# A change to a kernel

A Trainium2 kernel in Tile for eight cores. Each change is traced through the code before it is run; then its result is given, and at the end why.

## The inputs

From the reference program:

~~~python
D_MODEL = 2048
BATCH = 1
SEQ = 256
DEPTH = 1
D_FF = 5632
POOL_WINDOWS = (2, 4, 8, 16)
POOL_GROUPS = 4
POOL_GROUP_DIM = 256
POOL_WIDTH = POOL_GROUPS * POOL_GROUP_DIM
N_HEADS = 16
N_KV_GROUPS = 4
HEADS_PER_GROUP = N_HEADS // N_KV_GROUPS
HEAD_DIM = 128
Q_WIDTH = N_HEADS * HEAD_DIM
KV_WIDTH = N_KV_GROUPS * HEAD_DIM
CMP_BLOCK = 32
CMP_STRIDE = 16
CMP_HIDDEN = 256
SEL_BLOCK = 64
SEL_TOPK = 16
WINDOW = 512
NSA_Q_BLOCK = 64
N_NSA_BRANCHES = 3
FORCE_BONUS = 1000.0
IN_WIDTH = POOL_WIDTH + Q_WIDTH + 6 * KV_WIDTH + N_NSA_BRANCHES * N_HEADS + 2 * D_MODEL
RMS_EPS = 1e-6
kernel_name = 'hybrid_pool_nsa_macaron_block'
_drawn_inputs = setup_float32
def setup_float32(seed: int = 0) -> dict:
    key = jax.random.key(0)
    k = jax.random.split(key, 23)
    L = DEPTH
    f32 = jnp.float32
    def w(kk, shape, fan_in):
        return jax.random.normal(kk, shape, f32) * (fan_in ** -0.5)
    def gain(kk, shape):
        return 1.0 + 0.02 * jax.random.normal(kk, shape, f32)
    return {
        'x': jax.random.normal(k[0], (BATCH, SEQ, D_MODEL), f32),
        'ffn1_norm': gain(k[1], (L, D_MODEL)),
        'ffn1_w_gate': w(k[2], (L, D_MODEL, D_FF), D_MODEL),
        'ffn1_w_up': w(k[3], (L, D_MODEL, D_FF), D_MODEL),
        'ffn1_w_down': w(k[4], (L, D_FF, D_MODEL), D_FF),
        'mix_norm': gain(k[5], (L, D_MODEL)),
        'w_in': w(k[6], (L, D_MODEL, IN_WIDTH), D_MODEL),
        'pool_w': w(k[7], (L, POOL_GROUPS, POOL_GROUP_DIM, POOL_GROUP_DIM), POOL_GROUP_DIM),
        'pool_scale': gain(k[8], (L, POOL_WIDTH)),
        'cmp_pe_k': 0.1 * jax.random.normal(k[9], (L, CMP_BLOCK, HEAD_DIM), f32),
        'cmp_pe_v': 0.1 * jax.random.normal(k[10], (L, CMP_BLOCK, HEAD_DIM), f32),
        'cmp_k_w1': w(k[11], (L, CMP_BLOCK * HEAD_DIM, CMP_HIDDEN), CMP_BLOCK * HEAD_DIM),
        'cmp_k_w2': w(k[12], (L, CMP_HIDDEN, HEAD_DIM), CMP_HIDDEN),
        'cmp_v_w1': w(k[13], (L, CMP_BLOCK * HEAD_DIM, CMP_HIDDEN), CMP_BLOCK * HEAD_DIM),
        'cmp_v_w2': w(k[14], (L, CMP_HIDDEN, HEAD_DIM), CMP_HIDDEN),
        'w_pool_up': w(k[15], (L, POOL_WIDTH, D_MODEL), POOL_WIDTH),
        'w_nsa_up': w(k[16], (L, Q_WIDTH, D_MODEL), Q_WIDTH),
        'w_out': w(k[17], (L, D_MODEL, D_MODEL), D_MODEL),
        'ffn2_norm': gain(k[18], (L, D_MODEL)),
        'ffn2_w_gate': w(k[19], (L, D_MODEL, D_FF), D_MODEL),
        'ffn2_w_up': w(k[20], (L, D_MODEL, D_FF), D_MODEL),
        'ffn2_w_down': w(k[21], (L, D_FF, D_MODEL), D_FF),
        'final_norm': gain(k[22], (D_MODEL,)),
    }
def setup_float32(seed=0):
    import zlib
    import numpy as np
    out = dict(_drawn_inputs(seed))
    spreads = {}
    factors = {'ffn1_norm': 6.281,
     'mix_norm': 5.638,
     'pool_scale': 20.992,
     'cmp_pe_k': 111.962,
     'cmp_pe_v': 109.109,
     'ffn2_norm': 24.939,
     'final_norm': 22.712}
    for name, (base, spread) in spreads.items():
        noise = np.random.default_rng([zlib.crc32(name.encode()), seed]).standard_normal(out[name].shape)
        drawn = base * np.exp(spread * noise) if base else spread * noise
        out[name] = __import__('jax').numpy.asarray(drawn.astype(out[name].dtype))
    for name, factor in factors.items():
        out[name] = (out[name] * factor).astype(out[name].dtype)
    return out
def setup_inputs():
    return {k: jnp.asarray(v).astype(jnp.bfloat16) for k, v in setup_float32(0).items()}
~~~

## The kernel

This version passes the check below. Parts that the changes do not touch are left out, as marked.

~~~python
import ml_dtypes
import numpy as np
from concourse import bass, mybir
from concourse.replica_groups import get_cc_xor_peer_info, get_hbm_peer
BF = mybir.dt.bfloat16
F32 = mybir.dt.float32
ALU = mybir.AluOpType
AF = mybir.ActivationFunctionType
AX = mybir.AxisListType
ET = mybir.EngineType
D = 2048
KT = 16
FF = 704
NEG = -1e30
SCALE = 128 ** -0.5
EPS = 1e-6
WINS = (2, 4, 8, 16)
def input_shard_spec():
    r = ("core_a", "core_b", "hbm")
    return {
        "ffn1_w_gate": (None, None, r),
        "ffn1_w_up": (None, None, r),
# ... lines 23 to 58 left out
def kernel(tc, ins, outs):
    nc = tc.nc
    V, S, P, T = nc.vector, nc.scalar, nc.gpsimd, nc.tensor
# ... lines 62 to 69 left out
    with contextlib.ExitStack() as st:
        wp = st.enter_context(tc.sbuf_pool(name="wp", bufs=1))
        sp = st.enter_context(tc.sbuf_pool(name="sp", bufs=1))
        pp = st.enter_context(tc.psum_pool(name="pp", bufs=6))
        pq = st.enter_context(tc.psum_pool(name="pq", bufs=2))
        st.enter_context(tc.manual_schedule())
        def sb(shape, dt, name, tag=None):
            return sp.tile(shape, dt, name=name, tag=tag or name)
        def bank(name, dt=F32):
            return pp.tile([128, 512 if dt == F32 else 1024], dt, name=name, tag="ps")
        def small(name, dt=F32):
            return pq.tile([128, 512 if dt == F32 else 1024], dt, name=name, tag="sm")
        def mm(o, l, r, start, stop):
            return T.matmul(o, l, r, start=start, stop=stop, skip_group_check=True)
        H = (0, 1)
        bufA = [sb([128, 8, 384], BF, f"bufA_{h}") for h in H]
        bufB = [sb([128, 8, 258], BF, f"bufB_{h}") for h in H]
        kvr = [sb([128, 8, 128], BF, f"kvr_{h}") for h in H]
        ppr = [sb([128, 2, 32], F32, f"ppr_{h}") for h in H]
        def view(t, n):
            v = t[:].rearrange("p r f -> p (r f)")[:, :8 * n]
            return v.rearrange("p (r f) -> p r f", r=8)
        rs1 = [view(t, 256) for t in bufA]
        hr1 = [view(t, 258) for t in bufB]
        brc = [view(t, 384) for t in bufA]
        mrc = [view(t, 256) for t in bufB]
        hr2 = [view(t, 258) for t in bufA]
        rs2 = [view(t, 256) for t in bufB]
        frc = [view(t, 258) for t in bufA]
        shared = [t[:] for g in (bufA, bufB, kvr, ppr) for t in g]
        loads = []
        def after(i, j):
            tc.add_manual_dep(
                i.ins, j.ins.name,
                mybir.DependencyInfo(mybir.DependencyClass.Sync, mybir.DependencyReason.DATA),
                reason="load order",
            )
        gate = []
        def load(dst, src, window=3):
            i = nc.sync.dma_start(out=dst, in_=src)
            if gate:
                after(i, gate.pop())
            if len(loads) >= window:
                after(i, loads[-window])
            loads.append(i)
            return i
        const = sb([128, 417], BF, "const")
        xt = sb([128, 2, D], BF, "xt")
        g1r = sb([KT, 128], BF, "g1r")
        nc.scalar.dma_start(out=const[:], in_=const_d[:, :])
        nc.scalar.dma_start(out=g1r[:], in_=ins["ffn1_norm"][0].rearrange("(k p) -> k p", p=128))
        xv = ins["x"][0].rearrange("(h p) d -> p h d", p=128)
        def load_x(c):
            load(xt[:, :, 512 * c:512 * c + 512], xv[:, :, 512 * c:512 * c + 512])
        def load_gu(wg, wu, nm, tags, between=None):
            tiles = []
            for c in range(4):
                t = wp.tile([128, 4, 2 * FF], BF, name=f"{nm}_{c}", tag=tags[c])
                for a in range(2):
                    if between and (c, a) != (3, 1):
                        between(2 * c + a)
                    r = slice(512 * c + 256 * a, 512 * c + 256 * a + 256)
                    load(t[:, 2 * a:2 * a + 2, :FF], wg[0, r, :].rearrange("(k p) n -> p k n", p=128))
                    load(t[:, 2 * a:2 * a + 2, FF:], wu[0, r, :].rearrange("(k p) n -> p k n", p=128))
                tiles.append(t)
            return tiles
        def load_down(wd, nm, tags):
            tiles = []
            for c in range(3):
                t = wp.tile([128, 2, D], BF, name=f"{nm}_{c}", tag=tags[c])
                for a in range(2):
                    r = 256 * c + 128 * a
                    n = 128 if r < 640 else 64
                    load(t[:n, a, :1024], wd[0, r:r + n, :1024])
                    load(t[:n, a, 1024:], wd[0, r:r + n, 1024:])
                    tiles.append(t[:, a])
            return tiles
        gu1 = load_gu(ins["ffn1_w_gate"], ins["ffn1_w_up"], "gu1", ["ga", "gb", "gc", "gd"], lambda i: load_x({0: 0, 1: 1, 3: 2, 5: 3}[i]) if i in (0, 1, 3, 5) else None)
        xs = sb([128, 2, 256], BF, "xs")
        nc.sync.dma_start(out=xs[:], in_=xv[:, :, bass.ds(256 * pid, 256)])
# ... lines 150 to 163 left out
        w1 = wp.tile([128, KT, 512], BF, name="w1", tag="w1")
        wtm = wp.tile([128, KT, 304], BF, name="wtm", tag="wtm")
        w2 = [wp.tile([128, KT, 256], BF, name=f"w2_{i}", tag=("ga", "gb")[i]) for i in range(2)]
        win = ins["w_in"][0]
        def load_in(dst, c0, off, n, kk):
            if True:
                src = win[1024 * kk:1024 * kk + 1024, bass.ds(off, n)] if not isinstance(off, int) else \
                    win[1024 * kk:1024 * kk + 1024, off:off + n]
                load(dst[:, 8 * kk:8 * kk + 8, c0:c0 + n], src.rearrange("(k p) n -> p k n", p=128))
# ... lines 173 to 178 left out
        def loads_1():
            load_in(w1, 0, 1024 + 256 * pid, 256, 1)
            load_in(wtm, 0, off_b, 256, 0)
        cw1 = [wp.tile([128, KT, 256], BF, name=f"cw1_{i}", tag=("gc", "gd")[i]) for i in range(2)]
        cw2 = wp.tile([128, 2, 2, 128], BF, name="cw2", tag="cw2")
        pw = wp.tile([128, 2, 128], BF, name="pw", tag="pw")
        wpu = wp.tile([128, 8, 256], BF, name="wpu", tag="wd_2")
        wnu = wp.tile([128, KT, 256], BF, name="wnu", tag="wd_0")
        wo = wp.tile([128, KT, 256], BF, name="wo", tag="wd_1")
        def loads_2():
# ... lines 189 to 191 left out
            for i in range(2):
                for k in H:
                    load_in(w2[i], 0, 6192 + 2048 * i + 256 * pid, 256, k)
            for i, nm in enumerate(("k", "v")):
                for a in range(2):
                    load(cw1[i][:, 8 * a:8 * a + 8], ins[f"cmp_{nm}_w1"][0, 1024 * a:1024 * a + 1024].rearrange("(k p) n -> p k n", p=128))
# ... lines 198 to 209 left out
        one = const[:, 416:417]
        identf = sb([128, 128], F32, "identf")
        V.tensor_copy(out=identf[:], in_=ident)
        onesf = sb([128, 128], F32, "onesf")
        V.memset(onesf[:], 1.0)
        mhalf = sb([128, 1], F32, "mhalf")
        V.memset(mhalf[:], -0.5)
        def tofloat(src, n, name):
            t = sb([128, n], F32, name)
            V.tensor_copy(out=t[:], in_=src)
            return t
        hid1 = sb([128, 6, 256], BF, "hid1", tag="hid")
        P.memset(hid1[64:128, 5, :], 0.0)
        P.memset(wd1[5][64:128, :], 0.0)
        cc = st.enter_context(
            tc.collective(replica_groups=[list(range(8))], shared_outs=shared, sems=20)
        )
        sems = iter(cc.sems)
        def bcast(dst, src, **kw):
            s = next(sems)
            inc = cc.remote_dma_broadcast_einops(dst.bitcast(F32), src.bitcast(F32), remote_sem=s, **kw)
            cc.wait_inc(s, inc, acquire=[dst])
        mark = sb([128, 512], BF, "mark")
        def sent():
            return P.memset(mark[:], 0.0)
        def allgather(dst, src):
            bcast(dst, src, repeat="R p f -> S p R f")
        def alltoall(dst, src):
            bcast(dst, src, rearrange="R p S f -> S p R f")
        def pair(dst, src):
            s = next(sems)
            for arm in tc.SwitchCoreId([ET.Pool], n=128):
                peer = get_hbm_peer(arm.pa)
                d = dst[:, arm.logical % 2]
                cc.remote_dma_fused([
                    bass.RemoteDMATransfer(dma_engine_mask=m, srcs=[src], dsts=[bass.Dst(d, rid=rid, pnc=pnc, write_sem=s.sem)])
                    for m, rid, pnc in ((0x00FF, arm.pa.rid, arm.pa.pnc), (0xFF00, peer.peer_routing_id, peer.peer_pid))
                ])
            cc.wait_inc(s, 16, acquire=[dst[:]])
        def quad_exchange(dst, src):
            s = next(sems)
            for arm in tc.SwitchCoreId([ET.Pool], n=128):
                ln = arm.logical % 4
                todo = []
                for x in range(4):
# ... lines 255 to 272 left out
            cc.wait_inc(s, 16, acquire=[dst[:]])
        def rms_cols(ssq, name):
            a = sb([128, 1], F32, name + "_a")
            V.tensor_scalar(out=a[:], in0=ssq, scalar1=1.0 / D, scalar2=EPS, op0=ALU.mult, op1=ALU.add)
            b = sb([128, 1], F32, name + "_b")
            P.tensor_tensor(out=b[:], in0=a[:], in1=mhalf[:], op=ALU.pow)
            return b
        def rms_bcast(rstd, dst, name):
            dg = sb([128, 128], F32, name + "_dg")
            V.tensor_scalar(out=dg[:], in0=identf[:], scalar1=rstd[:, 0:1], scalar2=None, op0=ALU.mult)
            ps = small(name + "_ps")
            T.matmul(ps[:, :128], onesf[:], dg[:], start=True, stop=True)
            V.tensor_copy(out=dst, in_=ps[:, :128])
        def bc(ap, n, w):
            return ap.unsqueeze(1).to_broadcast([128, n, w])
        def joint(tiles, nm):
            t = wp.tile([128, KT, 128], BF, name=nm, tag="joint")
            def part(k0, n, eng):
                eng(
                    out=t[:, k0:k0 + n, :].rearrange("p k (a c) -> p k a c", a=2),
                    in_=tiles[k0 // 4][:, k0 % 4:k0 % 4 + n].rearrange("p k (a c) -> p k a c", a=2)[:, :, :, 640:704],
                )
            return t, part
        def wcol(tiles, k, i):
            kind, j = i
            if kind == "x":
                return j[:, k, :]
            t = tiles[k // 4][:, k % 4, :]
            if kind == "g":
                return t[:, 128 * j:128 * j + 128]
            return t[:, FF + 128 * j:FF + 128 * j + 128]
        xT = sb([128, KT, 256], BF, "xT", tag="xT")
        jt1, jpart1 = joint(gu1, "jt1")
        ssx = sb([128, 2, 4], F32, "ssx")
        junk = sb([128, 512], BF, "junk")
        gps = small("g1p", BF)
        T.transpose(gps[:, :KT], g1r[:, :], ident[:KT, :KT])
        g1f = sb([128, KT], F32, "g1f")
        V.tensor_copy(out=g1f[:], in_=gps[:, :KT])
        def xchunk(c):
            ps = small(f"xtp{c}", BF)
            for j in range(4):
                k = 4 * c + j
                for h in H:
                    T.transpose(ps[:, 256 * j + 128 * h:256 * j + 128 * h + 128], xt[:, h, 128 * k:128 * k + 128], ident)
            for j in range(4):
                k = 4 * c + j
                if j % 2 == 0:
                    V.tensor_scalar(out=xT[:, k, :], in0=ps[:, 256 * j:256 * j + 256], scalar1=g1f[:, k:k + 1], scalar2=None, op0=ALU.mult)
                else:
                    S.activation(out=xT[:, k, :], in_=ps[:, 256 * j:256 * j + 256], func=AF.Copy, scale=g1f[:, k:k + 1])
            for h in H:
                S.activation(out=junk[:], in_=xt[:, h, 512 * c:512 * c + 512], func=AF.Square, accum_out=ssx[:, h, c:c + 1])
        order1 = [5, 0, 1, 2, 3, 4]
        banks = {i: bank(f"f1_{i}") for i in order1}
        def f1mm(i, k):
            b = banks[i]
            if i < 5:
                mm(b[:, :256], wcol(gu1, k, ("g", i)), xT[:, k, :], k == 0, k == KT - 1)
                mm(b[:, 256:], wcol(gu1, k, ("u", i)), xT[:, k, :], False, k == KT - 1)
            else:
                mm(b[:, :256], wcol(gu1, k, ("x", jt1)), xT[:, k, :], k == 0, k == KT - 1)
        def f1evict(i):
            gs = sb([128, 2, 256], BF, f"gs1_{i}", tag=f"gs1_{i % 2}")
            si = sb([128, 256], BF, f"si1_{i}", tag=f"si1_{i % 2}")
            if i < 5:
                V.tensor_tensor(out=gs[:], in0=banks[i][:].rearrange("p (a b) -> p a b", a=2), in1=bc(rbc1[:], 2, 256), op=ALU.mult)
                S.activation(out=si[:], in_=gs[:, 0, :], func=AF.Silu)
                V.tensor_tensor(out=hid1[:, i, :], in0=gs[:, 1, :], in1=si[:], op=ALU.mult)
            else:
                V.tensor_tensor(out=gs[:64, 0, :], in0=banks[i][:64, :256], in1=rbc1[:64], op=ALU.mult)
                V.tensor_tensor(out=gs[:64, 1, :], in0=banks[i][64:128, :256], in1=rbc1[64:128], op=ALU.mult)
                S.activation(out=si[:64], in_=gs[:64, 0, :], func=AF.Silu)
                V.tensor_tensor(out=hid1[:64, i, :], in0=gs[:64, 1, :], in1=si[:64], op=ALU.mult)
        xchunk(0)
        for c in range(3):
            for a in range(2):
                jpart1(4 * c + 2 * a, 2, V.tensor_copy)
                for k in range(4 * c + 2 * a, 4 * c + 2 * a + 2):
                    for i in order1[1:] + order1[:1]:
                        f1mm(i, k)
                if a == 0:
                    xchunk(c + 1)
        ssq = sb([128, 2], F32, "ssq")
        V.tensor_reduce(out=ssq[:], in_=ssx[:], axis=AX.X, op=ALU.add)
        rbc1 = sb([128, 256], F32, "rbc1")
        for h in H:
            rms_bcast(rms_cols(ssq[:, h:h + 1], f"rx{h}"), rbc1[:, 128 * h:128 * h + 128], f"rx{h}")
        for a in range(2):
            jpart1(12 + 2 * a, 2, V.tensor_copy)
        for i in order1:
            for k in range(12, KT):
                f1mm(i, k)
            f1evict(i)
        gmf = tofloat(gm[:], 2, "gmf")
        g2f = tofloat(g2[:], 2, "g2f")
        pscf = tofloat(psc[:], 1, "pscf")
        yp1 = sb([128, 2, KT, 128], BF, "yp1", tag="xT")
        def d1mm(ps, j, m, k, h, first, last):
            mm(ps[:, 128 * j:128 * j + 128], wd1[k][:, 128 * m:128 * m + 128], hid1[:, k, 128 * h:128 * h + 128], first, last)
        def d1evict(h, b, ps, eng):
            eng(out=yp1[:, h, 4 * b:4 * b + 4, :].rearrange("p a b -> p (a b)"), in_=ps[:])
        def down1(h):
            todo = range(4)
            if h == 0:
                ps2 = [bank(f"d1_0{b}") for b in range(2)]
                for ks in (order1[:4], order1[4:]):
                    for b in range(2):
                        for j in range(4):
                            for k in ks:
                                d1mm(ps2[b], j, 4 * b + j, k, 0, j == 0 and k == order1[0], k == order1[5])
                        if ks[-1] == order1[5]:
                            d1evict(0, b, ps2[b], S.copy if b % 2 == 0 else V.tensor_copy)
                todo = range(2, 4)
            for b in todo:
                ps = bank(f"d1_{h}{b}")
                for j in range(4):
                    for k in order1:
                        d1mm(ps, j, 4 * b + j, k, h, k == order1[0], k == order1[5])
                d1evict(h, b, ps, V.tensor_copy if h == 0 and b % 2 == 1 else S.copy)
        def send1(h):
            alltoall(rs1[h], yp1[:, h].rearrange("p (s m) f -> p s (m f)", s=8))
        def sum8(src, name):
            a = sb([128, 4, 256], BF, name + "_a", tag="sum_a")
            V.tensor_tensor(out=a[:], in0=src[:, 0:4, :], in1=src[:, 4:8, :], op=ALU.add)
            b = sb([128, 2, 256], F32, name + "_b", tag="sum_b")
            V.tensor_tensor(out=b[:], in0=a[:, 0:2, :], in1=a[:, 2:4, :], op=ALU.add)
            c = sb([128, 256], F32, name + "_c", tag="sum_c")
            V.tensor_tensor(out=c[:], in0=b[:, 0, :], in1=b[:, 1, :], op=ALU.add)
            return c
        def share_a(hT, gf, name):
            pay = sb([128, 258], BF, name + "_pay")
            sq = sb([128, 2, 128], BF, name + "_sq")
            S.activation(out=sq[:], in_=hT[:], func=AF.Square)
            for m in range(2):
                V.tensor_scalar(out=pay[:, 128 * m:128 * m + 128], in0=hT[:, m, :], scalar1=gf[:, m:m + 1], scalar2=None, op0=ALU.mult)
            return pay, sq
        def share_b(ps_, dst, name):
            pay, sq = ps_
            ps = small(name + "_ss")
            for m in range(2):
                mm(ps[:, 0:1], sq[:, m, :], one, m == 0, m == 1)
            V.tensor_copy(out=pay[:, 256:258].bitcast(F32), in_=ps[:, 0:1])
            allgather(dst, pay[:])
        h1T = [sb([128, 2, 128], F32, f"h1T_{h}") for h in H]
        h2T = [sb([128, 2, 128], F32, f"h2T_{h}") for h in H]
        def resid1(h):
            c = sum8(rs1[h], f"s1_{h}")
            V.scalar_tensor_tensor(out=h1T[h][:], in0=c[:].rearrange("p (a b) -> p a b", a=2), scalar=0.5, in1=xrT[:, :, 128 * h:128 * h + 128], op0=ALU.mult, op1=ALU.add)
            return share_a(h1T[h], gmf, f"sh1_{h}")
        halfi = sb([128, 128], BF, "halfi")
        P.tensor_scalar(out=halfi[:], in0=ident, scalar1=0.5, scalar2=None, op0=ALU.mult)
        def resid1_pe(h):
            ps = small(f"s1_{h}")
            o = ps[:, :256]
            for r in range(8):
                mm(o, halfi[:], rs1[h][:, r, :], r == 0, False)
            mm(o.rearrange("p (a b) -> p a b", a=2), ident, xrT[:, :, 128 * h:128 * h + 128], False, True)
            v = o.rearrange("p (a b) -> p a b", a=2)
            r = share_a(v, gmf, f"sh1_{h}")
            S.copy(out=h1T[h][:], in_=v)
            return r
        def norm_a(src, name):
            q = sb([128, 1], F32, name + "_q")
            V.tensor_reduce(out=q[:], in_=src.bitcast(F32)[:, :, 128:129].rearrange("p r o -> p o r"), axis=AX.X, op=ALU.add)
            rt = rms_cols(q[:], name)
            dg = sb([128, 128], F32, name + "_dg")
            V.tensor_scalar(out=dg[:], in0=identf[:], scalar1=rt[:, 0:1], scalar2=None, op0=ALU.mult)
            return rt, dg
        def norm_b(ra, name):
            rt, dg = ra
            rb = sb([128, 128], F32, name + "_bc")
            ps = small(name + "_ps")
            T.matmul(ps[:, :128], onesf[:], dg[:], start=True, stop=True)
            V.tensor_copy(out=rb[:], in_=ps[:, :128])
            return rt, rb
        def kslice(t, k):
            return t[:, k // 2, 128 * (k % 2):128 * (k % 2) + 128]
# ... lines 451 to 459 left out
        V.tensor_copy(out=xrT[:].rearrange("p a b -> p (a b)"), in_=psx[:, :512])
# ... lines 461 to 471 left out
        def pj1(h):
            ps = bank(f"pj1_{h}")
            for m in (2, 3, 0, 1):
                for k in range(KT):
                    mm(ps[:, 128 * m:128 * m + 128], w1[:, k, 128 * m:128 * m + 128], kslice(hr1[h], k), k == 0, k == KT - 1)
            return ps
        def pj1_out(h, ps):
            rt, rb = nrm1[h]
            p3 = ps[:].rearrange("p (a b) -> p a b", a=4)
            V.tensor_tensor(out=kvs[h][:, 0:256].rearrange("p (a b) -> p a b", a=2), in0=p3[:, 2:4], in1=bc(rb[:], 2, 128), op=ALU.mult)
            V.tensor_tensor(out=qT[h][:], in0=p3[:, 0:2], in1=bc(rb[:], 2, 128), op=ALU.mult)
        def pjt(h):
            rt, rb = nrm1[h]
            ps2 = bank(f"pjt_{h}")
            for k in range(KT):
                mm(ps2[:, :304], kslice(hr1[h], k), wtm[:, k, :], k == 0, k == KT - 1)
            S.activation(out=kvs[h][:, 256:512], in_=ps2[:, 0:256], func=AF.Copy, scale=rt[:, 0:1])
            quad_exchange(kvr[h], kvs[h][:])
            rh = sb([128, 1], F32, f"rth_{h}")
            V.tensor_scalar(out=rh[:], in0=rt[:], scalar1=0.5, scalar2=None, op0=ALU.mult)
            gt = sb([128, 48], F32, f"gt_{h}")
            S.activation(out=gt[:], in_=ps2[:, 256:304], func=AF.Tanh, scale=rh[:, 0:1])
            V.tensor_scalar(out=gsel[h][:], in0=gt[:].rearrange("p (b n) -> p b n", b=3)[:, :, bass.ds(2 * vpid, 2)], scalar1=0.5, scalar2=0.5, op0=ALU.mult, op1=ALU.add)
        pj2bank = {}
        def pj2(h, a):
            rt, rb = nrm1[h]
            if a == 0:
                pj2bank[h] = bank(f"pj2_{h}")
            ps = pj2bank[h]
            for m in (2 * a, 2 * a + 1):
                for k in range(KT):
                    mm(ps[:, 128 * m:128 * m + 128], w2[m // 2][:, k, 128 * (m % 2):128 * (m % 2) + 128], kslice(hr1[h], k), k == 0, k == KT - 1)
            gl = sb([128, 2, 128], F32, f"gl_{h}{a}", tag=f"gl{a}")
            V.tensor_tensor(out=gl[:], in0=ps[:, 256 * a:256 * a + 256].rearrange("p (a b) -> p a b", a=2), in1=bc(rb[:], 2, 128), op=ALU.mult)
            S.activation(out=tg[h][:, 256 * a:256 * a + 256], in_=gl[:].rearrange("p a b -> p (a b)"), func=AF.Tanh, scale=0.5)
        HX = sb([128, 4, 16], F32, "HX")
        HB = sb([128, 4, 16], BF, "HB")
        bpay = [sb([128, 384], BF, f"bpay_{h}") for h in H]
        def cmp1(h):
            cx = sb([128, 2, 8, 16], BF, f"cx_{h}")
            for i in range(2):
                V.tensor_tensor(out=cx[:, i], in0=kvr[h][:, i].rearrange("p (c q) -> p c q", c=8), in1=bc(peT[:, i, :], 8, 16), op=ALU.add)
            ps = small(f"cp_{h}")
            for i in range(2):
                for m in range(2):
                    o = ps[:, 16 * i + 8 * m:16 * i + 8 * m + 8]
                    for p in range(16):
                        mm(o, cw1[i][:, p, 128 * m:128 * m + 128], cx[:, i, :, p], p == 0, p == 15)
            pps = sb([128, 32], F32, f"pps_{h}")
            V.tensor_copy(out=pps[:], in_=ps[:, :32])
            pair(ppr[h], pps[:])
        def poolmix(h):
            ps = small(f"pm_{h}")
            for j in range(2):
                o = ps[:, 128 * j:128 * j + 128]
                if h == 0:
                    mm(o, kvr[0][:, 6 + j], pmat[:, 0:128], True, True)
                else:
                    mm(o, kvr[0][:, 6 + j], pmat[:, 128:256], True, False)
                    mm(o, kvr[1][:, 6 + j], pmat[:, 256:384], False, True)
            pl = sb([128, 2, 128], BF, f"pl_{h}")
            S.copy(out=pl[:].rearrange("p a b -> p (a b)"), in_=ps[:, :256])
            ps2 = small(f"pa_{h}")
            for j in range(2):
                mm(ps2[:, :128], pw[:, j, :], pl[:, j, :], j == 0, j == 1)
            S.activation(out=bpay[h][:, 256:384], in_=ps2[:, :128], func=AF.Copy, scale=pscf[:, 0:1])
        def cmp2(h):
            n = 7 if h == 0 else 15
            a = [ppr[h][:, s].rearrange("p (g c) -> p g c", g=4) for s in range(2)]
            if h == 0:
                V.tensor_tensor(out=HX[:, :, 0:7], in0=a[0][:, :, 0:7], in1=a[1][:, :, 1:8], op=ALU.add)
                lo = 0
            else:
                pa = ppr[0][:, 0].rearrange("p (g c) -> p g c", g=4)
                V.tensor_tensor(out=HX[:, :, 7:8], in0=pa[:, :, 7:8], in1=a[1][:, :, 0:1], op=ALU.add)
                V.tensor_tensor(out=HX[:, :, 8:15], in0=a[0][:, :, 0:7], in1=a[1][:, :, 1:8], op=ALU.add)
                lo = 7
            th = sb([128, 4, 16], F32, f"th_{h}")
            S.activation(out=th[:, :, lo:n], in_=HX[:, :, lo:n], func=AF.Tanh, scale=0.5)
            V.scalar_tensor_tensor(out=HB[:, :, lo:n], in0=th[:, :, lo:n], scalar=1.0, in1=HX[:, :, lo:n], op0=ALU.add, op1=ALU.mult)
            ps = small(f"c2_{h}")
            for m in range(2):
                mm(ps[:, 0:n], cw2[:, 0, m, :], HB[:, m, 0:n], m == 0, m == 1)
            for m in range(2):
                mm(ps[:n, 128:256], HB[:, 2 + m, 0:n], cw2[:, 1, m, :], m == 0, m == 1)
            kc = sb([128, 16], BF, f"kc_{h}")
            vc = sb([16, 128], BF, f"vc_{h}")
            S.activation(out=kc[:, 0:n], in_=ps[:, 0:n], func=AF.Copy, scale=0.5)
            S.activation(out=vc[:n, :], in_=ps[:n, 128:256], func=AF.Copy, scale=0.5)
            return n, kc, vc
        att = [{}, {}]
        def attn_s(h):
            a = att[h]
            w = 128 * (h + 1)
            mx = a["mx"] = sb([128, 4], F32, f"mx_{h}")
            if h == 0:
                sbk = bank("sc0")
                s4 = sbk[:].rearrange("p (a b) -> p a b", a=4)
                for b in range(2):
                    for e in range(2):
                        mm(s4[:, 2 * b + e], qT[0][:, e, :], kvr[0][:, 2 + b], b + e == 0, False)
                mm(s4, ident, bc(maska, 4, 128), False, True)
                V.tensor_reduce(out=mx[:], in_=s4, axis=AX.X, op=ALU.max)
                sview = [s4[:, j] for j in range(4)]
            else:
                sview = []
                for b in range(2):
                    sbk = bank(f"sc1{b}")
                    s2 = sbk[:].rearrange("p (a b) -> p a b", a=2)
                    for e in range(2):
                        for kb in range(2):
                            mm(s2[:, e, 128 * kb:128 * kb + 128], qT[1][:, e, :], kvr[kb][:, 2 + b], e + kb == 0, False)
                    mm(s2, ident, bc(maskb, 2, 256), False, True)
                    V.tensor_reduce(out=mx[:, 2 * b:2 * b + 2], in_=s2, axis=AX.X, op=ALU.max)
                    sview += [s2[:, 0], s2[:, 1]]
            a["sview"] = sview
        def exps(h, views, mx, pr, nm):
            n = len(views)
            nb = sb([128, n], F32, f"nb{nm}_{h}")
            V.tensor_scalar(out=nb[:], in0=mx[:], scalar1=-1e29, scalar2=-SCALE, op0=ALU.max, op1=ALU.mult)
            sm = sb([128, n], F32, f"sm{nm}_{h}")
            for j in range(n):
                S.activation(out=pr[j], in_=views[j], func=AF.Exp, bias=nb[:, j:j + 1], scale=SCALE, accum_out=sm[:, j:j + 1])
            return sm
        def coef(h, sm, g, nm, n):
            cf = sb([128, n], F32, f"cf{nm}_{h}")
            V.tensor_scalar(out=cf[:], in0=sm[:], scalar1=1e-30, scalar2=None, op0=ALU.max)
            V.reciprocal(out=cf[:], in_=cf[:])
            V.tensor_tensor(out=cf[:], in0=cf[:], in1=g, op=ALU.mult)
            dg = sb([128, n, 128], BF, f"dg{nm}_{h}", tag=f"dg{nm}")
            for j in range(n):
                V.tensor_scalar(out=dg[:, j, :], in0=ident, scalar1=cf[:, j:j + 1], scalar2=None, op0=ALU.mult)
            return dg
        def attn_e(h):
            a = att[h]
            w = 128 * (h + 1)
            pr = a["pr"] = sb([128, 4, w], BF, f"pr_{h}", tag="pr")
            sm = exps(h, a["sview"], a["mx"], [pr[:, j, :] for j in range(4)], "s")
            a["dg"] = coef(h, sm, gsel[h][:, 1:3].rearrange("p a b -> p (a b)"), "s", 4)
        def attn_c(h):
            a = att[h]
            n, kc, a["vc"] = cmp2(h)
            cb = small(f"scc_{h}")
            c2 = cb[:, :2 * n].rearrange("p (a b) -> p a b", a=2)
            for e in range(2):
                mm(c2[:, e], qT[h][:, e, :], kc[:, 0:n], e == 0, False)
            mm(c2, ident, bc(maskc[h][:, 0:n], 2, n), False, True)
            mx = sb([128, 2], F32, f"mxc_{h}")
            V.tensor_reduce(out=mx[:], in_=c2, axis=AX.X, op=ALU.max)
            pc = a["pc"] = sb([128, 2, 16], BF, f"pc_{h}")
            sm = exps(h, [c2[:, e] for e in range(2)], mx, [pc[:, e, 0:n] for e in range(2)], "c")
            a["dgc"] = coef(h, sm, gsel[h][:, 0], "c", 2)
            a["n"] = n
        def attn_p(h):
            a = att[h]
            nk = h + 1
            pr, dg = a["pr"], a["dg"]
            pt = a["pt"] = sb([128, 4 * nk, 128], BF, f"pt_{h}", tag="pt")
            for b in range(nk):
                ps = bank(f"pt_{h}{b}")
                for j in range(4):
                    mm(ps[:, 128 * j:128 * j + 128], pr[:, j, 128 * b:128 * b + 128], dg[:, j, :], j == 0, True)
                dst = pt[:, 4 * b:4 * b + 4, :].rearrange("p a b -> p (a b)")
                if b == 0:
                    V.tensor_copy(out=dst, in_=ps[:])
                else:
                    S.copy(out=dst, in_=ps[:])
        def attn_pc(h):
            a = att[h]
            n = a["n"]
            ps = small(f"ptc_{h}")
            for e in range(2):
                mm(ps[:n, 128 * e:128 * e + 128], a["pc"][:, e, 0:n], a["dgc"][:, e, :], e == 0, True)
            pct = a["pct"] = sb([16, 256], BF, f"pct_{h}")
            S.copy(out=pct[:n, :], in_=ps[:n, :256])
        def attn_o(h):
            a = att[h]
            nk, n = h + 1, a["n"]
            po = bank(f"po_{h}")
            for e in range(2):
                o = po[:, 128 * e:128 * e + 128]
                first = True
                for b in range(2):
                    for kb in range(nk):
                        mm(o, kvr[kb][:, 4 + b], a["pt"][:, 4 * kb + 2 * b + e, :], first, False)
                        first = False
                mm(o, a["vc"][:n, :], a["pct"][:n, 128 * e:128 * e + 128], False, True)
            V.tensor_copy(out=bpay[h][:, 0:256], in_=po[:, :256])
            allgather(brc[h], bpay[h][:])
        def up(h):
            ps = bank(f"up_{h}")
            for j in range(2):
                for r in range(8):
                    mm(ps[:, 128 * j:128 * j + 128], wpu[:, r, 128 * j:128 * j + 128], brc[h][:, r, 256:384], r == 0, r == 7)
            for j in range(2):
                for k in range(KT):
                    mm(ps[:, 256 + 128 * j:384 + 128 * j], wnu[:, k, 128 * j:128 * j + 128], kslice(brc[h], k), k == 0, k == KT - 1)
            t = sb([128, 512], F32, f"mg_{h}", tag="mg")
            V.scalar_tensor_tensor(out=t[:], in0=tg[h][:], scalar=1.0, in1=ps[:], op0=ALU.add, op1=ALU.mult)
            mp = sb([128, 256], BF, f"mp_{h}")
            V.tensor_tensor(out=mp[:], in0=t[:, 0:256], in1=t[:, 256:512], op=ALU.add)
            allgather(mrc[h], mp[:])
        h2tok = [sb([128, 256], F32, f"h2tok_{h}") for h in H]
        def wout(h):
            ps = bank(f"wo_{h}")
            for j in range(2):
                for k in range(KT):
                    mm(ps[:, 128 * j:128 * j + 128], wo[:, k, 128 * j:128 * j + 128], kslice(mrc[h], k), k == 0, k == KT - 1)
            V.scalar_tensor_tensor(out=h2T[h][:], in0=ps[:, :256].rearrange("p (a b) -> p a b", a=2), scalar=0.5, in1=h1T[h][:], op0=ALU.mult, op1=ALU.add)
            return share_a(h2T[h], g2f, f"sh2_{h}")
        def wout_tok(h):
            pt = small(f"h2t_{h}")
            for j in range(2):
                T.transpose(pt[:, 128 * j:128 * j + 128], h2T[h][:, j, :], identf[:])
            S.copy(out=h2tok[h][:], in_=pt[:, :256])
        hid2t = sb([128, 2, 6, 128], BF, "hid2", tag="hid")
        hid2 = [hid2t[:, h] for h in H]
        jt2, jpart2 = joint(gu2, "jt2")
        nrm2 = [None, None]
        def ffn2_mm(h, b):
            ps = bank(f"f2_{h}{b}")
            if b < 2:
                tl = [("g", 2 * b), ("g", 2 * b + 1), ("u", 2 * b), ("u", 2 * b + 1)]
            else:
                tl = [("x", jt2), ("g", 4), ("u", 4)]
            for m, i in enumerate(tl):
                for k in range(KT):
                    mm(ps[:, 128 * m:128 * m + 128], wcol(gu2, k, i), kslice(hr2[h], k), k == 0, k == KT - 1)
            return ps
        def ffn2_out(h, b, ps):
            rt, rb = nrm2[h]
            if True:
                gs = sb([128, 4, 128], BF, f"gs2_{h}{b}", tag=f"gs1_{b}")
                si = sb([128, 2, 128], BF, f"si2_{h}{b}", tag=f"si2_{b}")
                p3 = ps[:].rearrange("p (a b) -> p a b", a=4)
                if b < 2:
                    V.tensor_tensor(out=gs[:], in0=p3, in1=bc(rb[:], 4, 128), op=ALU.mult)
                    S.activation(out=si[:], in_=gs[:, 0:2, :], func=AF.Silu)
                    V.tensor_tensor(out=hid2[h][:, 2 * b:2 * b + 2, :], in0=gs[:, 2:4, :], in1=si[:], op=ALU.mult)
                else:
                    V.tensor_tensor(out=gs[:, 0:2], in0=p3[:, 1:3], in1=bc(rb[:], 2, 128), op=ALU.mult)
                    S.activation(out=si[:, 0, :], in_=gs[:, 0, :], func=AF.Silu)
                    V.tensor_tensor(out=hid2[h][:, 4, :], in0=gs[:, 1, :], in1=si[:, 0, :], op=ALU.mult)
                    V.tensor_tensor(out=gs[:64, 2, :], in0=p3[:64, 0, :], in1=rb[:64], op=ALU.mult)
                    V.tensor_tensor(out=gs[:64, 3, :], in0=p3[64:128, 0, :], in1=rb[64:128], op=ALU.mult)
                    S.activation(out=si[:64, 1, :], in_=gs[:64, 2, :], func=AF.Silu)
                    V.tensor_tensor(out=hid2[h][:64, 5, :], in0=gs[:64, 3, :], in1=si[:64, 1, :], op=ALU.mult)
        yp2 = sb([128, 2, D], BF, "yp2", tag="xT")
        order2 = [5, 4, 0, 1, 2, 3]
        rs2p = [bufB[1][:].rearrange("p r f -> p (r f)")[:, 1024 * p:1024 * p + 1024].rearrange("p (r f) -> p r f", r=8) for p in H]
        def down2(h):
            y = yp2[:, h]
            pss = [bank(f"d2_{h}{b}") for b in range(4)]
            def cols(k, b):
                w = wd2[k]
                if h == 0:
                    return w[:, 512 * b:512 * b + 512]
                return w.rearrange("p (s a f) -> p s a f", s=8, a=2)[:, 4 * (b % 2):4 * (b % 2) + 4, b // 2, :]
            def go(b, ks):
                o = pss[b][:] if h == 0 else pss[b][:].rearrange("p (s f) -> p s f", s=4)
                for k in ks:
                    mm(o, hid2[h][:, k, :], cols(k, b), k == order2[0], k == order2[5])
            def ev(b):
                (S.copy if b % 2 == 0 else V.tensor_copy)(out=y[:, 512 * b:512 * b + 512], in_=pss[b][:])
            for b in range(2):
                go(b, order2[:4])
            for b in range(2):
                go(b, order2[4:])
                ev(b)
            if h == 1:
                alltoall(rs2p[0], y[:, :1024].rearrange("p (s f) -> p s f", s=8))
            for b in range(2, 4):
                go(b, order2)
                ev(b)
            if h == 1:
                alltoall(rs2p[1], y[:, 1024:].rearrange("p (s f) -> p s f", s=8))
            else:
                alltoall(rs2[h], y.rearrange("p (s f) -> p s f", s=8))
        def final_tail():
            ps = small("s2_1")
            for p in H:
                for r in range(8):
                    mm(ps[:, 128 * p:128 * p + 128], halfi[:], rs2p[p][:, r, :], r == 0, r == 7)
            h3 = sb([128, 256], F32, "h3_1", tag="h1T_1")
            V.tensor_tensor(out=h3[:], in0=ps[:, :256], in1=h2tok[1][:], op=ALU.add)
            final_send(1, h3)
        obt = sb([128, 2, 8, 256], BF, "obt", tag="xt")
        def final(h):
            c = sum8(rs2[h], f"s2_{h}")
            h3 = sb([128, 256], F32, f"h3_{h}", tag=f"h1T_{h}")
            V.scalar_tensor_tensor(out=h3[:], in0=c[:], scalar=0.5, in1=h2tok[h][:], op0=ALU.mult, op1=ALU.add)
            final_send(h, h3)
        def final_send(h, h3):
            pay = sb([128, 258], BF, f"fp_{h}")
            jk = sb([128, 256], BF, f"fj_{h}")
            S.activation(out=jk[:], in_=h3[:], func=AF.Square, accum_out=pay[:, 256:258].bitcast(F32))
            V.tensor_tensor(out=pay[:, 0:256], in0=h3[:], in1=gfin[:], op=ALU.mult)
            allgather(frc[h], pay[:])
        def final_out(h):
            q = sb([128, 1], F32, f"fq_{h}")
            V.tensor_reduce(out=q[:], in_=frc[h].bitcast(F32)[:, :, 128:129].rearrange("p r o -> p o r"), axis=AX.X, op=ALU.add)
            rt = rms_cols(q[:], f"fr_{h}")
            ob = obt[:, h]
            V.tensor_scalar(out=ob[:, 0:5], in0=frc[h][:, 0:5, 0:256], scalar1=rt[:, 0:1], scalar2=None, op0=ALU.mult)
            S.activation(out=ob[:, 5:8], in_=frc[h][:, 5:8, 0:256], func=AF.Copy, scale=rt[:, 0:1])
            rows = out[0, 128 * h:128 * h + 128, :].rearrange("p (a b) -> p a b", a=8)
            nc.sync.dma_start(out=rows[:, 0:5], in_=ob[:, 0:5])
            (nc.scalar if h else nc.sync).dma_start(out=rows[:, 5:8], in_=ob[:, 5:8])
        def nrm1a(h):
            nrm1[h] = norm_a(hr1[h], f"n1_{h}")
        def nrm1b(h):
            nrm1[h] = norm_b(nrm1[h], f"n1_{h}")
        nrm1a(0)
        p1 = pj1(0)
        nrm1b(0)
        pj1_out(0, p1)
        pay1 = resid1(1)
        share_b(pay1, hr1[1], "sh1_1")
        pjt(0)
        peT = sb([128, 2, 16], F32, "peT")
        pps_ = small("pep", BF)
        for i in range(2):
            T.transpose(pps_[:, 16 * i:16 * i + 16], pek[:, i, :], ident[:16, :16])
        V.tensor_copy(out=peT[:].rearrange("p a b -> p (a b)"), in_=pps_[:, :32])
        pj2(0, 0)
        pj2(0, 1)
        cmp1(0)
        attn_s(0)
        poolmix(0)
        attn_e(0)
        nrm1a(1)
        p1 = pj1(1)
        nrm1b(1)
        pj1_out(1, p1)
        attn_c(0)
        attn_p(0)
        pjt(1)
        attn_pc(0)
        attn_o(0)
        pj2(1, 0)
        cmp1(1)
        up(0)
        pj2(1, 1)
        attn_s(1)
        attn_e(1)
        poolmix(1)
        attn_c(1)
        attn_p(1)
        attn_pc(1)
        attn_o(1)
        w0 = wout(0)
        share_b(w0, hr2[0], "sh2_0")
        wout_tok(0)
        up(1)
        P.memset(hid2t[64:128, :, 5, :], 0.0)
        P.memset(wd2[5][64:128, :], 0.0)
        for k in range(0, KT, 4):
            jpart2(k, 4, V.tensor_copy)
        nrm2[0] = norm_a(hr2[0], "n2_0")
        f = ffn2_mm(0, 2)
        nrm2[0] = norm_b(nrm2[0], "n2_0")
        ffn2_out(0, 2, f)
        w1_ = wout(1)
        f = ffn2_mm(0, 0)
        share_b(w1_, hr2[1], "sh2_1")
        wout_tok(1)
        ffn2_out(0, 0, f)
        f = ffn2_mm(0, 1)
        ffn2_out(0, 1, f)
        down2(0)
        nrm2[1] = norm_a(hr2[1], "n2_1")
        f = ffn2_mm(1, 2)
        nrm2[1] = norm_b(nrm2[1], "n2_1")
        ffn2_out(1, 2, f)
        f = ffn2_mm(1, 0)
        ffn2_out(1, 0, f)
        final(0)
        f = ffn2_mm(1, 1)
        ffn2_out(1, 1, f)
        final_out(0)
        down2(1)
        final_tail()
        final_out(1)
~~~

## The check

Each version is built for the chip and then run in the instruction-level simulator with its race detector on. The run must end, and the outputs must be finite and agree with the reference within bounds. A version can fail by a data race, a semaphore race, a deadlock, NaN or inf, wrong values, a read of memory that it has not written, or a refusal by the build. The simulator fills memory that was never written with NaN and refuses most reads of bytes that still belong to an earlier tile. Tile gives a tile its slot at its first write; tiles of one tag take their slots in the order in which the code first writes them, while other ready work may be reordered; a deadlock over slots is found when the kernel is built. The race detector takes semaphore waits and drains, with what follows from them, as order. Queue order serves between TensorE's matmuls and transposes, except in the row-tile case below; on another engine it does not order a compute instruction's write after an earlier compute instruction's read, whatever the distance. It also counts as data races, when nothing orders them, two engines on one PSUM bank and 32-partition quadrant, reads included; two matmuls from different row tiles of one tiling mode into one bank and quadrant; and two Pool instructions in which different Q7 cores both read or both write the same 16 partitions, the cores being counted from each operand's start partition. A wait on an engine's compute instruction covers its earlier compute instructions. Most reads of SBUF or PSUM bytes last written under another tensor's name are refused, padding included.

## Change 1, to the kernel above

~~~diff
--- before.py
+++ after.py
@@ -92,11 +92,12 @@
         rs1 = [view(t, 256) for t in bufA]
         hr1 = [view(t, 258) for t in bufB]
         brc = [view(t, 384) for t in bufA]
-        mrc = [view(t, 256) for t in bufB]
+        bufC = sb([128, 8, 256], BF, "bufC")
+        mrc = [view(bufB[0], 256), view(bufC, 256)]
         hr2 = [view(t, 258) for t in bufA]
         rs2 = [view(t, 256) for t in bufB]
         frc = [view(t, 258) for t in bufA]
-        shared = [t[:] for g in (bufA, bufB, kvr, ppr) for t in g]
+        shared = [t[:] for g in (bufA, bufB, kvr, ppr, [bufC]) for t in g]
         loads = []
         def after(i, j):
             tc.add_manual_dep(
@@ -229,7 +230,7 @@
             s = next(sems)
             inc = cc.remote_dma_broadcast_einops(dst.bitcast(F32), src.bitcast(F32), remote_sem=s, **kw)
             cc.wait_inc(s, inc, acquire=[dst])
-        mark = sb([128, 512], BF, "mark")
+        mark = sb([128, 128], BF, "mark")
         def sent():
             return P.memset(mark[:], 0.0)
         def allgather(dst, src):
@@ -305,6 +306,9 @@
         jt1, jpart1 = joint(gu1, "jt1")
         ssx = sb([128, 2, 4], F32, "ssx")
         junk = sb([128, 512], BF, "junk")
+        warm = sb([128, 1], F32, "warm")
+        V.memset(warm[:], 0.0)
+        S.activation(out=warm[:], in_=warm[:], func=AF.Silu)
         gps = small("g1p", BF)
         T.transpose(gps[:, :KT], g1r[:, :], ident[:KT, :KT])
         g1f = sb([128, KT], F32, "g1f")
@@ -323,7 +327,7 @@
                     S.activation(out=xT[:, k, :], in_=ps[:, 256 * j:256 * j + 256], func=AF.Copy, scale=g1f[:, k:k + 1])
             for h in H:
                 S.activation(out=junk[:], in_=xt[:, h, 512 * c:512 * c + 512], func=AF.Square, accum_out=ssx[:, h, c:c + 1])
-        order1 = [5, 0, 1, 2, 3, 4]
+        order1 = [0, 1, 2, 3, 4, 5]
         banks = {i: bank(f"f1_{i}") for i in order1}
         def f1mm(i, k):
             b = banks[i]
@@ -347,23 +351,28 @@
         xchunk(0)
         for c in range(3):
             for a in range(2):
-                jpart1(4 * c + 2 * a, 2, V.tensor_copy)
+                jpart1(4 * c + 2 * a, 2, P.tensor_copy)
                 for k in range(4 * c + 2 * a, 4 * c + 2 * a + 2):
-                    for i in order1[1:] + order1[:1]:
+                    for i in order1:
                         f1mm(i, k)
                 if a == 0:
                     xchunk(c + 1)
         ssq = sb([128, 2], F32, "ssq")
         V.tensor_reduce(out=ssq[:], in_=ssx[:], axis=AX.X, op=ALU.add)
         rbc1 = sb([128, 256], F32, "rbc1")
-        for h in H:
-            rms_bcast(rms_cols(ssq[:, h:h + 1], f"rx{h}"), rbc1[:, 128 * h:128 * h + 128], f"rx{h}")
+        rxa = [rms_cols(ssq[:, h:h + 1], f"rx{h}") for h in H]
         for a in range(2):
-            jpart1(12 + 2 * a, 2, V.tensor_copy)
-        for i in order1:
+            jpart1(12 + 2 * a, 2, P.tensor_copy)
+        order1 = [0, 5, 1, 2, 3, 4]
+        for n, i in enumerate(order1):
             for k in range(12, KT):
                 f1mm(i, k)
-            f1evict(i)
+            if n == 1:
+                for h in H:
+                    rms_bcast(rxa[h], rbc1[:, 128 * h:128 * h + 128], f"rx{h}")
+                f1evict(order1[0])
+            if n:
+                f1evict(i)
         gmf = tofloat(gm[:], 2, "gmf")
         g2f = tofloat(g2[:], 2, "g2f")
         pscf = tofloat(psc[:], 1, "pscf")
@@ -536,6 +545,8 @@
                 mm(ps2[:, :128], pw[:, j, :], pl[:, j, :], j == 0, j == 1)
             S.activation(out=bpay[h][:, 256:384], in_=ps2[:, :128], func=AF.Copy, scale=pscf[:, 0:1])
         def cmp2(h):
+            att[h]["c2n"] = cmp2a(h)
+        def cmp2a(h):
             n = 7 if h == 0 else 15
             a = [ppr[h][:, s].rearrange("p (g c) -> p g c", g=4) for s in range(2)]
             if h == 0:
@@ -549,6 +560,8 @@
             th = sb([128, 4, 16], F32, f"th_{h}")
             S.activation(out=th[:, :, lo:n], in_=HX[:, :, lo:n], func=AF.Tanh, scale=0.5)
             V.scalar_tensor_tensor(out=HB[:, :, lo:n], in0=th[:, :, lo:n], scalar=1.0, in1=HX[:, :, lo:n], op0=ALU.add, op1=ALU.mult)
+            return n
+        def cmp2b(h, n):
             ps = small(f"c2_{h}")
             for m in range(2):
                 mm(ps[:, 0:n], cw2[:, 0, m, :], HB[:, m, 0:n], m == 0, m == 1)
@@ -610,7 +623,7 @@
             a["dg"] = coef(h, sm, gsel[h][:, 1:3].rearrange("p a b -> p (a b)"), "s", 4)
         def attn_c(h):
             a = att[h]
-            n, kc, a["vc"] = cmp2(h)
+            n, kc, a["vc"] = cmp2b(h, a["c2n"])
             cb = small(f"scc_{h}")
             c2 = cb[:, :2 * n].rearrange("p (a b) -> p a b", a=2)
             for e in range(2):
@@ -717,7 +730,7 @@
                     S.activation(out=si[:64, 1, :], in_=gs[:64, 2, :], func=AF.Silu)
                     V.tensor_tensor(out=hid2[h][:64, 5, :], in0=gs[:64, 3, :], in1=si[:64, 1, :], op=ALU.mult)
         yp2 = sb([128, 2, D], BF, "yp2", tag="xT")
-        order2 = [5, 4, 0, 1, 2, 3]
+        order2 = [0, 1, 2, 3, 4, 5]
         rs2p = [bufB[1][:].rearrange("p r f -> p (r f)")[:, 1024 * p:1024 * p + 1024].rearrange("p (r f) -> p r f", r=8) for p in H]
         def down2(h):
             y = yp2[:, h]
@@ -733,14 +746,15 @@
                     mm(o, hid2[h][:, k, :], cols(k, b), k == order2[0], k == order2[5])
             def ev(b):
                 (S.copy if b % 2 == 0 else V.tensor_copy)(out=y[:, 512 * b:512 * b + 512], in_=pss[b][:])
-            for b in range(2):
+            early = 3 if h == 0 else 2
+            for b in range(early):
                 go(b, order2[:4])
-            for b in range(2):
+            for b in range(early):
                 go(b, order2[4:])
                 ev(b)
             if h == 1:
                 alltoall(rs2p[0], y[:, :1024].rearrange("p (s f) -> p s f", s=8))
-            for b in range(2, 4):
+            for b in range(early, 4):
                 go(b, order2)
                 ev(b)
             if h == 1:
@@ -784,9 +798,9 @@
         nrm1a(0)
         p1 = pj1(0)
         nrm1b(0)
-        pj1_out(0, p1)
         pay1 = resid1(1)
         share_b(pay1, hr1[1], "sh1_1")
+        pj1_out(0, p1)
         pjt(0)
         peT = sb([128, 2, 16], F32, "peT")
         pps_ = small("pep", BF)
@@ -796,11 +810,12 @@
         pj2(0, 0)
         pj2(0, 1)
         cmp1(0)
+        poolmix(0)
         attn_s(0)
-        poolmix(0)
+        nrm1a(1)
         attn_e(0)
-        nrm1a(1)
         p1 = pj1(1)
+        cmp2(0)
         nrm1b(1)
         pj1_out(1, p1)
         attn_c(0)
@@ -809,46 +824,47 @@
         attn_pc(0)
         attn_o(0)
         pj2(1, 0)
+        attn_s(1)
         cmp1(1)
+        poolmix(1)
+        attn_e(1)
         up(0)
-        pj2(1, 1)
-        attn_s(1)
-        attn_e(1)
-        poolmix(1)
+        cmp2(1)
         attn_c(1)
         attn_p(1)
         attn_pc(1)
         attn_o(1)
+        pj2(1, 1)
         w0 = wout(0)
         share_b(w0, hr2[0], "sh2_0")
         wout_tok(0)
         up(1)
         P.memset(hid2t[64:128, :, 5, :], 0.0)
         P.memset(wd2[5][64:128, :], 0.0)
+        nrm2[0] = norm_a(hr2[0], "n2_0")
         for k in range(0, KT, 4):
             jpart2(k, 4, V.tensor_copy)
-        nrm2[0] = norm_a(hr2[0], "n2_0")
-        f = ffn2_mm(0, 2)
+        f = ffn2_mm(0, 0)
         nrm2[0] = norm_b(nrm2[0], "n2_0")
-        ffn2_out(0, 2, f)
+        ffn2_out(0, 0, f)
         w1_ = wout(1)
-        f = ffn2_mm(0, 0)
+        f = ffn2_mm(0, 1)
         share_b(w1_, hr2[1], "sh2_1")
         wout_tok(1)
-        ffn2_out(0, 0, f)
-        f = ffn2_mm(0, 1)
         ffn2_out(0, 1, f)
+        f = ffn2_mm(0, 2)
+        ffn2_out(0, 2, f)
         down2(0)
         nrm2[1] = norm_a(hr2[1], "n2_1")
-        f = ffn2_mm(1, 2)
+        f = ffn2_mm(1, 0)
         nrm2[1] = norm_b(nrm2[1], "n2_1")
-        ffn2_out(1, 2, f)
-        f = ffn2_mm(1, 0)
         ffn2_out(1, 0, f)
-        final(0)
         f = ffn2_mm(1, 1)
         ffn2_out(1, 1, f)
+        final(0)
+        f = ffn2_mm(1, 2)
+        ffn2_out(1, 2, f)
+        down2(1)
         final_out(0)
-        down2(1)
         final_tail()
         final_out(1)
~~~

### Trace

1. Hunks in order.
 - `bufC`, [128, 8, 256] bf16, 4096 bytes per partition, becomes `mrc[1]` and joins `shared`.
 - `mark` shrinks from 1024 to 256 bytes.
 - `warm`, [128,1] F32, is set and passed through Silu.
 - `order1` becomes [0..5], then [0,5,1,2,3,4]; `jpart1` moves to Pool; `rms_bcast` follows the second bank's matmuls.
 - `cmp2` splits into `cmp2a` and `cmp2b`.
 - `order2` becomes [0..5]; `down2(0)` pre-runs three banks.
 - `pj1_out(0)`, `poolmix`, `attn_s`, `nrm1a(1)`, `up(0)`, `pj2(1,1)`, the ffn2 blocks, `final(0)` and `final_out(0)` move.

2. Space: growth is 4096 - 768 bytes plus the small `warm`. The tags of `gu2` and `wd2` and several tiles are in left-out lines, so no total can be formed. `view(bufC, 256)` covers 8*256 = 2048 elements, exactly the tile, and bitcasts to 128 F32 per row.

3. `warm`: `V.memset(warm[:], 0.0)` precedes the in-place activation, so written bytes are read. Nothing reads the result.

4. FFN1 orders. The first loop runs banks 0..5, each its own PSUM tile, k = 0..11. For i < 5 the gate half has start at k = 0 and the up half has start False. The Trainium skill's PSUM page says a start clears the written-bits of the whole 2 KiB bank in the quadrants written, so the up half overwrites first and then adds. The rebinding comes after that loop; `f1mm` never reads `order1`.
 The last loop: n=0 runs bank 0; n=1 runs bank 5, writes `rbc1` for both halves, evicts 0, then 5; n=2..5 evict 1,2,3,4. Every bank is evicted once, after `rbc1` is written. Tags `gs1_{i%2}` are written in that code order.

5. `down1` reads `order1` late: [0,5,1,2,3,4]. For h=0 the chunks are [0,5,1,2] and [3,4]; start is at j=0, k=0, the first matmul of the bank. Columns j=1..3 find clear bits. Stop and eviction test `order1[5]` = 4, last in the second chunk. hid1 rows 64:128 of k=5 are zeroed by `P.memset(hid1[64:128, 5, :], 0.0)`.

6. `P.tensor_copy` in `jpart1`: input and output are SBUF, [128,2,2,64], bf16, starting at partition 0, so Pool may do it. Could two Pool writes collide through different Q7 cores? The `jt1` pieces cover disjoint k and all start at partition 0, so among themselves no two cores meet; the memsets starting at 64, on `hid1` and `wd1`, write partitions 64 to 127 through other cores than the `jt1` copies do, so they need an order against them even though the bytes differ. PE reads of `jt1` are cross-engine accesses that Tile orders.

7. `cmp2` split: `cmp2a` returns n into `att[h]["c2n"]`; `cmp2(0)` runs before `attn_c(0)` and `cmp2(1)` before `attn_c(1)`. `cmp2b` uses only h, n, HB and cw2, and ends with `return n, kc, vc`. HB columns 0:7 come from h=0, 7:15 from h=1; `cmp2b(1)` reads 0:15, all written. `cmp2a(1)` writes 7:15 only, beside the 0:7 that `cmp2b(0)` reads.

8. Cross-core reuse of `bufB[1]`. `pj2(1,1)` now reads `hr1[1]` after `attn_o(1)` is sent. Could a peer's `up(1)` write these bytes early? It now writes `bufC`, which has no earlier user. The next remote writer of `bufB[1]` is a peer's `down2(1)`. That needs this core's `hr2[1]` payload, made from `wout(1)`, which reads `mrc[1]`, including this core's `up(1)` part. `up(1)` reads `tg[1]`, written from `pj2(1,1)`'s bank. The chain covers the read through `in0=tg[h][:]`.

9. Other buffers.
 - `bufB[0]`: peers' `up(0)` need `brc[0]`, sent after the PE passed `pj2(0,1)`; rs2[0] needs `hr2[0]`, sent after `wout(0)`.
 - `bufA[1]`: peers' `attn_o(1)` need `qT[1]`, hence `hr1[1]`, hence this core's `resid1(1)`, the last reader of `rs1[1]`. hr2[1] needs `mrc[1]`, made after `up(1)` read `brc[1]`.
 - `frc[0]` needs rs2[0], sent after hid2 of h=0 and so after all reads of `hr2[0]`. `frc[1]` needs both rs2p sends, after ffn2 of h=1.

10. Semaphores: the order of `next(sems)` is unchanged. share hr1[1], quad 0, pair 0, quad 1, brc 0, pair 1, mrc 0, brc 1, then hr2[0], mrc 1 and the rest keep their sequence. No call is added, so 20 still covers them.

11. Can an earlier wait close a cycle? `nrm1a(1)` makes Vector wait for `hr1[1]` before `attn_e(0)`; all cores send `hr1[1]` before `pjt(0)`, and no sender needs `attn_e(0)`. `cmp2(0)` waits for `ppr[0]`, sent at `cmp1(0)`. `norm_a(hr2[0])` ahead of `jpart2` waits on a payload sent before `up(1)`; the sender needs no `jpart2`. `final_out(0)` after `down2(1)` waits for payloads sent before `down2(1)`.

12. PSUM slots. `pj2_1` is first written in `pj2(1,0)` and held until `pj2(1,1)`. Between them come sc10, sc11, up_0, pt_10, pt_11, po_1, six tiles over six slots. Would `po_1` need the slot of `pj2_1`? Under strict rotation yes, and the build would find a cycle. But Tile takes slots from a free pool: at `po_1`, sc10 and sc11 are done after `attn_e(1)`, up_0 after its merge. At most pj2_1, pt_10, pt_11 and po_1 need to be live, four of six. During `attn_s(1)` the live set is pj2_1, sc10, sc11. The small tag never needs more than two: c2 is read out before scc's users finish, and pm is copied before pa is used.

13. Single-slot SBUF tags: pr_1 is written in `attn_e(1)` after `attn_p(0)`; dgs and pt likewise follow their h=0 readers; `dgc` is read in `attn_pc(0)` before `attn_c(1)`. `w2[1]` is held longer, but the blocks now ahead of `pj2(1,1)` use no weight that was not already used, or already needed, ahead of it or by the h=0 pass. The tags of `gu2` are not shown.

14. `down2(0)` with early = 3: k=0..3 on banks 0,1,2, then 4,5 with `ev`, then bank 3 over all k. Start at k=0, stop at k=5, one group per bank. hid2[0..1], [2..3] and [4..5] come from `ffn2_out` b = 0, 1, 2, all before `down2`. For h=1 early is 2, so columns 0:1024 are evicted before `rs2p[0]` is sent. jt2 is filled before block 2 uses it.

15. Weighing: no failing line was found. Residual risks are the unseen space total and slot choice for `po_1` while `pj2_1` stays open. The riskiest new access is the late read of `hr1[1]` in `pj2(1,1)`, closed by `mrc = [view(bufB[0], 256), view(bufC, 256)]`. Forecast: it should build, run to the end and agree with the reference.

Verdict before the run: it passes the check (chance of passing: 83 in 100).

### Result

The version passed the check.

## Why change 1 passed

A near version failed with a data race:

~~~text
concourse.bass_interp.WorkerRaceCondition: Worker process crashed during simulation: 1 (exit code 1), 2 (exit code 1), 3 (exit code 1), 4 (exit code 1), 5 (exit code 1), 6 (exit code 1), 7 (exit code 1), 8 (exit code 1)
Worker 1 raised bass_rust.RaceCondition: Multi-core race on bufB_1_115: prior op issued by core 0, current op issued by core 1 (detected on core 0)
WRITE(bufB_1_115) without proper synchronization with prior op READ(bufB_1_115) which is core 0 PE instruction #1888, but this WRITE is only synchronized with core 0 PE instructions through #1850.
[cut]
~~~

From that version to this one:

~~~diff
--- before.py
+++ after.py
@@ -93,9 +93,10 @@
         hr1 = [view(t, 258) for t in bufB]
         brc = [view(t, 384) for t in bufA]
-        mrc = [view(t, 256) for t in bufB]
+        bufC = sb([128, 8, 256], BF, "bufC")
+        mrc = [view(bufB[0], 256), view(bufC, 256)]
         hr2 = [view(t, 258) for t in bufA]
         rs2 = [view(t, 256) for t in bufB]
         frc = [view(t, 258) for t in bufA]
-        shared = [t[:] for g in (bufA, bufB, kvr, ppr) for t in g]
+        shared = [t[:] for g in (bufA, bufB, kvr, ppr, [bufC]) for t in g]
         loads = []
         def after(i, j):
~~~

The easiest place to break is `pj2(1, 1)`, moved to follow `attn_o(1)`. It still reads `hr1[1]`, which is a view of `bufB[1]`, through `kslice(hr1[h], k)`.

A peer's `up(1)` needs nothing from this core later than its `brc[1]` payload, and that leaves at the end of `attn_o(1)`, ahead of those matmuls. In the near version, `mrc = [view(t, 256) for t in bufB]` sent that peer's result into the same bytes. The message fits this: core 1 writes `bufB_1_115`, ordered only after core 0's PE instructions through #1850, so the prior read by PE #1888 is not covered. The read is likely in `pj2(1, 1)`, and #1850 likely belongs to the work before the `brc[1]` send; neither id is decoded.

`mrc = [view(bufB[0], 256), view(bufC, 256)]` moves that push to bytes without an earlier user. The next remote writer of `bufB[1]` is a peer's `down2(1)`. It needs this core's `hr2[1]` payload, made by `wout(1)`, whose matmuls stand behind `pj2(1, 1)` on TensorE and need `mrc[1]`, whose own share reads `tg[1]`.

The deciding rule comes from the message: a remote write needs synchronization with the owner's earlier read. As a settled fact, `cc.wait_inc`, as called here, orders this core's later accesses to the buffers in `acquire=`; it does not hold a peer's push.

On a chip. No chip run of this version is shown, and a pass in the simulator leaves that open.

The trace in hindsight. The forecast was right. Step 8 decided it: it asked whether a peer's `up(1)` could write `bufB[1]` early, and closed that with `bufC` and the chain through `hr2[1]` and `tg[1]`. The near run confirms the hazard it asked about. Recounted: `mark` gives back 768 bytes and `bufC` takes 4096; `pj2_1` stays open across six later tiles of tag `ps`, which has six slots. Step 12 rested on slots coming from a free pool, and the pass settles that the build finds no cycle there. It also settles the space total of step 2. Step 13 left the tags of `gu2` open, since those lines are left out; the pass closes that for this build.

To carry over. When a read of a buffer that peers overwrite is moved past this core's send, check whether that send alone lets a peer push into the same bytes; if so, something must separate them, such as a later payload that depends on the read, or another destination.
